# A change to a kernel

A Trainium2 kernel in Tile. Each change is traced through the code before it is run; then its result is given, and at the end why.

## The inputs

From the reference program:

~~~python
D_MODEL = 1024
BATCH = 1
SEQ = 256
DEPTH = 2
GRID_W = 64
CTX_LEN = 256
HEAD_DIM = 64
ATTN_BLOCK = 128
WINDOW = 128
ROPE_THETA = 10000.0
NORM_EPS = 1e-6
N_MOD = 9
N_BRANCHES = 3
D_FF = 2816
A_HEADS = 8
A_KV_HEADS = 2
B_HEADS = 8
B_KV_HEADS = 2
C_HEADS = 8
C_NOPE_DIM = 64
C_ROPE_DIM = 32
C_QK_DIM = C_NOPE_DIM + C_ROPE_DIM
C_V_DIM = 64
C_Q_RANK = 384
C_KV_RANK = 256
A_Q = A_HEADS * HEAD_DIM
A_KV = A_KV_HEADS * HEAD_DIM
B_Q = B_HEADS * HEAD_DIM
B_KV = B_KV_HEADS * HEAD_DIM
C_OUT = C_HEADS * C_V_DIM
KV_SPLITS = (A_KV, A_KV, B_KV, B_KV, C_KV_RANK, C_ROPE_DIM)
Q_SPLITS = (A_Q, B_Q, C_Q_RANK)
GATE_COLS = N_BRANCHES * D_MODEL
KV_COLS = sum(KV_SPLITS)
IN_COLS = KV_COLS + sum(Q_SPLITS) + GATE_COLS
kernel_name = "hybrid_gated_tri_attention_dit_block"
~~~

The reference program's inputs, by name, type and shape:

~~~text
x: float32 [1, 256, 1024]
c: float32 [1, 1024]
ctx: float32 [1, 256, 1024]
c_ctx: float32 [1024]
ada_w: float32 [2, 1024, 9216]
ada_b: float32 [2, 9216]
ffn1_norm: float32 [2, 1024]
ffn1_w_in: float32 [2, 1024, 5632]
ffn1_w_out: float32 [2, 2816, 1024]
mix_norm: float32 [2, 1024]
mix_w_in: float32 [2, 1024, 5280]
a_q_norm: float32 [2, 64]
a_k_norm: float32 [2, 64]
a_sink: float32 [2, 8]
b_q_norm: float32 [2, 64]
b_k_norm: float32 [2, 64]
c_q_lat_norm: float32 [2, 384]
c_w_uq: float32 [2, 384, 768]
c_kv_lat_norm: float32 [2, 256]
c_w_ukv: float32 [2, 256, 1024]
c_q_norm: float32 [2, 96]
c_k_norm: float32 [2, 96]
w_branch_a: float32 [2, 512, 1024]
w_branch_b: float32 [2, 512, 1024]
w_branch_c: float32 [2, 512, 1024]
mix_w_out: float32 [2, 1024, 1024]
ffn2_norm: float32 [2, 1024]
ffn2_w_in: float32 [2, 1024, 5632]
ffn2_w_out: float32 [2, 2816, 1024]
~~~

## The kernel

This version passes the check below. Parts that the changes do not touch are left out, as marked.

~~~python
from contextlib import ExitStack
import concourse.bass as bass
import concourse.tile as tile
from concourse import mybir
F32 = mybir.dt.float32
F32R = mybir.dt.float32r
AF = mybir.ActivationFunctionType
ALU = mybir.AluOpType
AX = mybir.AxisListType
PSUM = bass.MemoryType.PSUM
D = 1024
KD = 8
TX = 256
NT = 512
DEPTH = 2
# ... lines 16 to 19 left out
RW, WH, Q4 = 2, 8, 3
# ... lines 21 to 28 left out
HALF = (slice(0, 256), slice(256, 512))
G_AQ, G_AK, G_BQ, G_BK = 0, 128, 256, 384
G_CQ, G_CK = 512, 576
G_SINK = 640
# ... lines 33 to 40 left out
class Kernel:
# ... lines 42 to 53 left out
        self.first = None
        self.turns = -1
    def T(self, tag, shape, dt=F32, bufs=1):
        self.n += 1
        return self.sb.tile(shape, dt, name=f"{tag}_{self.n}", tag=tag, bufs=bufs)
    def P(self, tag, shape=(128, 512)):
        self.n += 1
        return self.ps.tile(list(shape), F32, name=f"p{tag}_{self.n}", tag=tag)
# ... lines 62 to 64 left out
    def small(self, tag, n):
        return self.T(tag, [128, n], bufs=4)
    def w(self, shape=(128, 512), dt=F32):
        return self.T("w", list(shape), dt, bufs=4)
    def pt(self, shape=(128, 512), dt=F32):
        return self.T("p", list(shape), dt, bufs=3)
# ... lines 71 to 76 left out
    def split(self, hi, lo, src, gain=None):
        if gain is None:
            self.nc.scalar.activation(out=hi, in_=src, func=AF.Copy)
            self.nc.vector.tensor_tensor(out=lo, in0=src, in1=hi.bitcast(F32), op=ALU.subtract)
        else:
            self.nc.scalar.activation(out=hi, in_=src, func=AF.Copy, scale=gain)
            self.nc.vector.scalar_tensor_tensor(
                out=lo, in0=src, scalar=gain, in1=hi.bitcast(F32), op0=ALU.mult, op1=ALU.subtract)
# ... lines 85 to 106 left out
    def fetch(self, name, at, n, part=512):
        nc = self.nc
        src = self.t[name][at]
        if name == "ffn_out":
            src = src.rearrange("p k m -> p (k m)")
        self.nchunk += 1
        if (self.start is not None or self.first) and self.nchunk % 2 == 0:
            raw = self.T("q4", [128, 1024], bufs=Q4)
            if self.start is not None:
                nc.gpsimd.tensor_copy(out=raw[0:1, 0:1], in_=self.start)
        else:
            raw = self.T("raw", [128, 1024], bufs=RW)
# ... lines 119 to 129 left out
        if self.late is None:
            nc.sync.dma_start(out=raw[:, :n], in_=src)
            for c in range(0, n, part):
                take(c)
        else:
            nc.sync.dma_start(out=raw[:, :512], in_=src[:, :512])
            take(0)
            self.late.append(second_half)
        return parts
    def block(self, parts, k):
        c = slice(k % 4 * 128, k % 4 * 128 + 128)
        return tuple(w[:, c] for w in parts[k // 4])
    def begin(self, ap):
        self.start = self.T("start", [1, 1], bufs=2)
        self.nc.gpsimd.tensor_copy(out=self.start, in_=ap.bitcast(F32))
    def setup(self):
# ... lines 146 to 150 left out
        nc.scalar.activation(out=self.cond[:, :, 0:2], in_=cin, func=AF.Silu)
        self.ident = cp.tile([128, 128], F32, name="ident")
        nc.sync.dma_start(out=self.ident, in_=t["ident"])
        self.identr = cp.tile([128, 128], F32R, name="identr")
        nc.vector.tensor_copy(out=self.identr, in_=self.ident)
# ... lines 156 to 166 left out
    def setup2(self, after):
        nc, t, cp = self.nc, self.t, self.cp
        mask = self.w((128, 256))
        nc.sync.dma_start(out=mask, in_=t["mask"])
        self.mask = cp.tile([128, 256], F32R, name="maskr")
        nc.vector.tensor_copy(out=self.mask, in_=mask)
        self.cs64 = cp.tile([128, 2, 2, 64], F32, name="cs64")
        nc.gpsimd.tensor_copy(out=self.cs64[0:1, 0, 0, 0:1], in_=after)
        nc.sync.dma_start(out=self.cs64, in_=t["cs64"])
        self.cs32 = cp.tile([128, 2, 2, 32], F32, name="cs32")
        nc.gpsimd.tensor_copy(out=self.cs32[0:1, 0, 0, 0:1], in_=after)
# ... lines 178 to 188 stand in the diff
        def load():
            n = len(raws)
            if n < len(todo):
                raw = self.T(("pth", "ptl")[n % 2], [128, D], bufs=2)
                nc.gpsimd.tensor_copy(out=raw[:, 0:1], in_=self.pace)
                nc.sync.dma_start(out=raw, in_=self.t["ada_t"][todo[n]])
                raws.append(raw)
        for _ in range(ADA_LOOK):
# ... lines 197 to 199 left out
        for l, m in mods:
            streams = 1 if l == DEPTH - 1 and m > 4 else 2
            o = self.mods[l][:, m]
            for j in range(KD):
                load()
                raw = raws[n]
                n += 1
                go = self.small("go", 1)
# ... lines 208 to 214 stand in the diff
            b = self.adab[:, l, m].unsqueeze(2).to_broadcast([128, KD, streams])
            nc.vector.tensor_tensor(out=o[:, :, :streams], in0=o[:, :, :streams], in1=b, op=ALU.add)
            self.set_gains(l, m, slice(0, KD), streams)
            yield
    def ada_product(self, acc, g, lhsT, rhs, first, last):
        g *= 32
        self.nc.tensor.matmul(acc[g:g + 32], lhsT=lhsT, rhs=rhs, start=first, stop=last, tile_position=(0, g))
    def ada_first(self, c, slots):
        acc = self.P("v", (128, 256))
        raws = []
        for k, raw in enumerate(slots):
            src = self.t["ada_w"][0, 0:2, k, :, c * 512:(c + 1) * 512]
            self.nc.sync.dma_start(out=raw.rearrange("p (m n) -> p m n", m=2), in_=src.rearrange("m p n -> p m n"))
        yield
        for k, raw in enumerate(slots):
            for g in range(4):
                self.ada_product(acc, g, self.cond[:, k], raw[:, g * 256:(g + 1) * 256], k == 0, k == KD - 1)
            yield
        yield from self.set_mods(acc, [(0, 0), (0, 1)], 4 * c, 2)
    def set_mods(self, acc, mods, k0, nj):
        nc = self.nc
        np_ = 64 * len(mods)
        ks = slice(k0, k0 + 2 * nj)
# ... lines 238 to 240 left out
        tr = self.P("v", (128, nj, 4, 32))
        for j in range(nj):
            nc.tensor.transpose(
                tr[:, j].rearrange("p g x -> p (g x)")[:, :np_], sb[:np_, j * 128:(j + 1) * 128], self.ident[:np_, :np_])
        for i, (l, m) in enumerate(mods):
            v = tr[:, :, 2 * i:2 * i + 2, 0:2].rearrange("p j g x -> p g j x")
            o = self.mods[l][:, m, ks]
            b = self.adab[:, l, m, ks].rearrange("p (c j) -> p c j", c=2).unsqueeze(3).to_broadcast([128, 2, nj, 2])
            nc.vector.tensor_tensor(out=o.rearrange("p (c j) x -> p c j x", c=2), in0=v, in1=b, op=ALU.add)
            self.set_gains(l, m, ks, 2)
        yield
    def set_gains(self, l, m, ks, streams):
        nc = self.nc
        o = self.mods[l][:, m, ks, :streams]
        n, which = divmod(m, 3)
        if which == 1:
            nc.vector.scalar_tensor_tensor(
                out=self.G[l][:, n, ks, :streams], in0=o, scalar=1.0,
                in1=self.gn[:, l, n, ks].unsqueeze(2).to_broadcast([128, ks.stop - ks.start, streams]),
                op0=ALU.add, op1=ALU.mult,
            )
        if which == 2:
            nc.vector.tensor_scalar(out=self.gate[l][:, n, ks, :streams], in0=o, scalar1=0.5, scalar2=None, op0=ALU.mult)
# ... lines 264 to 277 left out
    def sumsq(self, k, half):
        nc = self.nc
        src = self.x[k][:, HALF[half]]
# ... lines 281 to 289 left out
        self.hl = self.T("hl", [128, KD, NT], F32R)
    def norm(self, l, n, half, apply=True):
# ... lines 292 to 320 left out
        for _ in range(n):
            self.nc.tensor.matmul(out[:, :128], lhsT=self.ident, rhs=self.ident, start=True, stop=True)
    def modulate(self, l, n, half, k, R, v=None):
# ... lines 324 to 344 left out
    def add_x(self, l, n, d, half, acc, sq, old=None):
# ... lines 346 to 352 left out
    def col_product(self, wt, nk, rhs, acc, cols, ks=None):
# ... lines 354 to 357 left out
    def residual(self, l, n, weights, nk, rhs, halves, final, fill, after=None, old=None):
        self.need(l, 3 * n + 2)
        last = KD - 4 if final and len(halves) == 2 else KD
# ... lines 361 to 382 left out
        for half in halves if final else ():
# ... lines 384 to 405 left out
        for si, (t0, nt) in enumerate(SPLITS):
# ... lines 407 to 448 left out
    def tok_product(self, l, name, width, kc, raw, tts, tag=None):
# ... lines 450 to 452 left out
        for c in range(nch):
            nk = min(kc, KD - c * kc)
            chunks.append((c * kc, nk, self.chunk(name, (l, slice(None), slice(c * kc * width, (c * kc + nk) * width)), nk * width, width)))
        for p in range(0, len(tts), 2):
            pair = tts[p:p + 2]
# ... lines 458 to 473 left out
    def bc(self, ap, shape, axis):
        return ap.unsqueeze(axis).to_broadcast(shape)
    def rope_tables(self, l):
# ... lines 477 to 485 left out
        for c0, n, s in ((G_AQ, 128, 0.125), (G_BQ, 128, 0.125), (G_CQ, 64, 96.0 ** -0.5)):
# ... lines 487 to 489 left out
        for c0 in (G_CQ, G_CK):
            tb = self.T(f"tab{c0}", [128, 2, 2, 32])
            for cs in range(2):
                nc.gpsimd.tensor_tensor(
                    out=tb[:, :, cs], in0=self.cs32[:, :, cs],
                    in1=self.bc(g[:, c0 + 32 * cs:c0 + 32 + 32 * cs], [128, 2, 32], 1), op=ALU.mult)
            self.tab[c0] = tb
        self.nsink = self.T("nsink", [128, 8])
        nc.vector.tensor_scalar(out=self.nsink, in0=g[:, G_SINK:G_SINK + 8], scalar1=-1.0, scalar2=None, op0=ALU.mult)
    def rope_tables64(self, cols):
        g = self.gt
        for c0 in cols:
            tb = self.T(f"tab{c0 % 256}", [128, 2, 2, 64])
            for cs in range(2):
                self.nc.gpsimd.tensor_tensor(
                    out=tb[:, :, cs], in0=self.cs64[:, :, cs],
                    in1=self.bc(g[:, c0 + 64 * cs:c0 + 64 * cs + 64], [128, 2, 64], 1), op=ALU.mult)
            self.tab[c0] = tb
    def rope(self, t, tb, nh, nd, pool=False):
# ... lines 509 to 511 left out
        for a, b in ((0, hd), (hd, 0)):
            nc.gpsimd.tensor_tensor(
                out=sw[:, :, a:a + hd], in0=t[:, :, b:b + hd],
                in1=self.bc(tb[:, 1, a:a + hd], [128, nh, hd], 1), op=ALU.mult)
        eng = nc.gpsimd if pool else nc.vector
        eng.tensor_tensor(out=t, in0=t, in1=self.bc(tb[:, 0], [128, nh, nd], 1), op=ALU.mult)
        nc.vector.tensor_tensor(out=t, in0=t, in1=sw, op=ALU.add)
    def scale_heads(self, t, r, nh, nd):
        self.nc.vector.tensor_tensor(out=t, in0=t, in1=self.bc(r, [128, nh, nd], 2), op=ALU.mult)
    def gain_heads(self, t, c0, nh, nd):
        self.nc.vector.tensor_tensor(out=t, in0=t, in1=self.bc(self.gt[:, c0:c0 + nd], [128, nh, nd], 1), op=ALU.mult)
    def head_sumsq(self, t, nh, nd):
# ... lines 524 to 526 left out
        ss = self.small("ss", nh)
        nc.vector.tensor_reduce(out=ss, in_=sq, axis=AX.X, op=ALU.add)
        return ss
    def prep_heads(self, t, c0, tt, nh, rq=None):
        r = self.rsqrt_mean(self.head_sumsq(t, nh, 64), nh, 1.0 / 64, rq)
        if rq is None:
            self.scale_heads(t, r, nh, 64)
        if tt < 2:
            self.rope(t, self.tab[c0][:, tt], nh, 64, c0 == G_BQ)
# ... lines 536 to 545 stand in the diff
            self.rope_tables64((c0,))
# ... lines 547 to 665 stand in the diff
        self.at = 0
        for k in early:
            for f in preps[k]:
                f()
        lead()
        for i in range(min(depth, n)):
            fill()
            steps[i][0]()
        for j in range(n):
            self.at = j
# ... lines 676 to 680 left out
            steps[j][1]()
            if j + depth < n:
                steps[j + depth][0]()
            if j and steps[j - 1][2]:
                steps[j - 1][2]()
        self.at = n
        fill()
        if steps[-1][2]:
            steps[-1][2]()
    def up_product(self, lat, wts, nk, width, raw, tts):
        nc = self.nc
        for i, tt in enumerate(tts):
            acc = self.P("ds"[i % 2], (128, width))
            tk = slice(tt * 128, (tt + 1) * 128)
            for k in range(nk):
                hi, lo = wts[k]
                self.mm3(acc, (lat[0][k][:, tk], lat[1][k][:, tk]), (hi, lo), k == 0, k == nk - 1)
            if i % 2:
                nc.vector.tensor_copy(out=raw[:, tt], in_=acc)
            else:
                nc.scalar.activation(out=raw[:, tt], in_=acc, func=AF.Copy)
    def c_head(self, raw, h, tts, tag, out, gain=None):
        nc = self.nc
        cols = slice(0, len(tts) * 128)
        tr = self.P(tag)
        for tt in tts:
            nc.tensor.transpose(tr[:96, tt * 128:(tt + 1) * 128], raw[:, tt, h, 0:96], self.ident)
        self.split(out[0][:96, cols], out[1][:96, cols], tr[:96, cols], gain=gain)
    def latent_norm(self, l, raw, nd, c0, tts):
        nc = self.nc
        gain = self.pt((128, nd))
        nc.sync.dma_start(out=gain, in_=self.t["gains"][l, :, c0:c0 + nd])
        for tt in tts:
            src = raw[tt][:, :nd]
# ... lines 715 to 719 left out
    def latent_heads(self, raw, nd, tts, dst, between):
        cols = slice(0, len(tts) * 128)
        for k in range(nd // 128):
            tr = self.P("t")
            for tt in tts:
                self.nc.tensor.transpose(tr[:, tt * 128:(tt + 1) * 128], raw[tt][:, k * 128:(k + 1) * 128], self.ident)
            self.split(dst[0][k][:, cols], dst[1][k][:, cols], tr[:, cols])
            between()
    def rope_key(self, ckv):
# ... lines 729 to 731 left out
        for tt in range(4):
            kr = ckv[tt][:, 256:288]
            sq = self.w((128, 32))
            nc.scalar.activation(out=sq, in_=kr, func=AF.Square, accum_out=skr[:, tt:tt + 1])
# ... lines 736 to 740 left out
        nc.vector.tensor_scalar(out=skr, in0=skr, scalar1=1.0 / 96, scalar2=EPS, op0=ALU.mult, op1=ALU.add)
        return krg, skr
    def c_queries(self, l, qT, q, hf, qtts):
        wq = []
        for k0, nk in ((0, 2), (2, 1)):
            wq += self.chunk("w_uq", (l, hf, slice(None), slice(k0 * 384, (k0 + nk) * 384)), nk * 384, 384)
        self.up_product(qT, wq, 3, 384, q[:, :, 4 * hf:4 * hf + 4].rearrange("p t h d -> p t (h d)"), qtts)
    def c_keys(self, l, kvT, kv, hf):
        self.up_product(kvT, self.chunk("w_ukv", (l, hf), 1024), 2, 512,
                        kv.rearrange("p t h d -> p t (h d)"), range(4))
    def prep_c_keys(self, kv, skr, rk):
        nc = self.nc
        for tt in range(4):
            nope = kv[:, tt, :, 0:64]
            ss = self.head_sumsq(nope, 4, 64)
            v = self.small("v", 4)
            nc.vector.tensor_scalar(out=v, in0=ss, scalar1=1.0 / 96, scalar2=skr[:, tt:tt + 1], op0=ALU.mult, op1=ALU.add)
            self.scale_heads(nope, self.pow(v, 4, rk[:, tt]), 4, 64)
    def prep_c_queries(self, q, hf, qtts):
        for tt in qtts:
            src = q[:, tt]
            self.rsqrt_mean(self.head_sumsq(src, 4, 96), 4, 1.0 / 96, self.rq[2][:, tt, 4 * hf:4 * hf + 4])
            if tt < 2:
                self.rope(src[:, :, 64:96], self.tab[G_CQ][:, tt], 4, 32)
            else:
                self.gain_heads(src[:, :, 64:96], G_CQ, 4, 32)
    def mla(self, kvs, q, krg, rk, yc, qtts, halves, steps, preps, depth, done):
        nc = self.nc
        both = len(halves) == 2
        for h in range(8):
            hf, i = divmod(h, 4)
# ... lines 772 to 779 stand in the diff
            def prep(hf=hf, i=i, h=h, got=got):
                def pair():
                    c = self.T("q4", [128, 2, NT], F32R, bufs=Q4)
                    return [c[:, j] for j in range(2)]
                got["k"] = pair()
                got["q"] = pair() if both else [v[:, h, HALF[1]] for v in (self.hh, self.hl)]
                self.last_k = got["k"][0]
                self.c_head(kvs[hf], i, range(4), "t", got["k"])
                self.c_head(q, h, qtts, "v", got["q"], self.gc[:96, 2:3])
            n = len(steps)
            per = 3 if both else 2
            at = min(n - 2 * per + 1, n - depth - 1)
# ... lines 792 to 805 stand in the diff
            self.col_product(wt, nk, rhs, acc, cols, (k, k + 1))
            yield (cols.stop - cols.start) * 3 / 2400
    def gate_tanh(self, l, b, d, whole, out):
        g = self.P("d")
        yield from self.col_fill(self.chunk("w_gate", (l, d, b), 1024), KD, self.h_rhs(), g, whole)
        self.nc.scalar.activation(out=out, in_=g[:, whole], func=AF.Tanh, scale=0.5)
    def merge(self, l, b, y, m, whole, ready=lambda: True, ths=None, out=None):
        nc, t = self.nc, self.t
        for d in range(KD):
            if b == 0:
                th = m[d][:, whole]
            elif ths:
                th = ths[d][:, whole]
            else:
                th = self.T("th", [128, NT])[:, whole]
                yield from self.gate_tanh(l, b, d, whole, th)
# ... lines 822 to 824 left out
            p = self.P("d")
            yield from self.col_fill(self.chunk("w_br", (l, d, b), 512), 4, yr, p, whole)
            nc.vector.scalar_tensor_tensor(out=th, in0=th, scalar=1.0, in1=p[:, whole], op0=ALU.add, op1=ALU.mult)
            if b == 1:
                nc.gpsimd.tensor_tensor(out=m[d][:, whole], in0=m[d][:, whole], in1=th, op=ALU.add)
            if b == 2:
                nc.vector.tensor_tensor(out=th, in0=m[d][:, whole], in1=th, op=ALU.add)
                self.split(out[0][d][:, whole], out[1][d][:, whole], th)
# ... lines 833 to 842 left out
    def mixer(self, l, last, after):
        nc, t = self.nc, self.t
        self.start = None
        halves = (0,) if last else (0, 1)
        qtts = (0, 1) if last else (0, 1, 2, 3)
        whole = slice(0, 256 * len(halves))
        nh = 256 * len(halves)
        scale = len(halves)
        def drain(gen):
            for _ in gen:
# ... lines 853 to 855 left out
        self.rq = [self.T(f"rq{b}", [128, 4, 8]) for b in range(3)]
        g3 = self.raw4(512)
        gen = self.tok_product(l, "w_kv", 512, 2, g3, (0, 1, 2, 3))
        for i, _ in enumerate(gen):
# ... lines 860 to 868 left out
        aq = self.T("m3", [128, 4, 512])
        aq = [aq[:, tt] for tt in range(4)]
        drain(self.tok_product(l, "w_aq", 512, 2, aq, qtts))
        for tt in qtts:
# ... lines 873 to 877 left out
        bq, ckv, cq = [], [], []
        steps, preps = [], {}
        for half in halves:
            self.gqa(0, aq, G_AQ, half, y[0], steps, preps, depth)
        na = len(steps)
        def branch_b():
            y[1] += [self.T(f"m{i}", [128, 4, NT], F32R) for i in (3, 4)]
        preps[na - depth, 0] = [branch_b]
        for half in halves:
            self.gqa(1, bq, G_BQ, half, y[1], steps, preps, depth)
        ready, have, ths = [], [], []
        def fill():
            def gates(ds):
                for d in ds:
                    m.append(self.T(f"x{d}", [128, NT]))
# ... lines 893 to 896 left out
            self.K[1] = self.k_heads(g3, 1)
            self.rope_tables64((G_BQ,))
            bq.extend(self.raw4(512))
            yield from self.tok_product(l, "w_bq", 512, 2, bq, qtts, "d")
            left = list(qtts)
            for i, us in enumerate(gates(range(4, KD))):
                if left and i % 3 == 0:
                    tt = left.pop(0)
                    self.prep_heads(bq[tt].rearrange("p (h d) -> p h d", h=8), G_BQ, tt, 8, self.rq[1][:, tt])
                yield us
            early = []
            if last:
                early += [v[:, HALF[1]] for v in m]
                for d in range(KD):
                    yield from self.gate_tanh(l, 1, d, whole, early[d])
            yield from self.merge(l, 0, y[0], m, whole, lambda: self.at > na)
            c = self.T("m0", [128, 4, 384])
            cq.extend(c[:, tt] for tt in range(4))
            yield from self.tok_product(l, "w_cq", 384, 2, cq, qtts, "d")
            self.latent_norm(l, cq, 384, G_CQL, qtts)
            have.append(True)
            c = self.T("m1", [128, 4, 288])
            ckv.extend(c[:, tt] for tt in range(4))
            yield from self.tok_product(l, "w_ckv", 288, 3, ckv, (0, 1, 2, 3), "d")
            self.latent_norm(l, ckv, 256, G_CKVL, range(4))
            have.append(True)
            yield from self.merge(l, 1, y[1], m, whole, lambda: ready, early)
            for i in (3, 4):
                c = self.T(f"m{i}", [128, 4, NT])
                ths.extend(c[:, j] for j in range(4))
            for d in range(KD):
                yield from self.gate_tanh(l, 2, d, whole, ths[d][:, whole])
# ... lines 929 to 934 stand in the diff
        self.attention(steps, preps, lambda: fill(us["a"] if self.at < na else us["b"]), depth, lambda: fill(us["q"]))
        t3 = [self.T("q4", [128, 2, NT], F32R, bufs=Q4) for _ in range(3)]
        qT = [[t3[s][:, 0], t3[s][:, 1], t3[2][:, s]] for s in range(2)]
        while not have:
            fill(1.0)
        self.latent_heads(cq, 384, qtts, qT, lambda: fill(us["latent"]))
        while len(have) < 2:
# ... lines 942 to 949 stand in the diff
        self.c_queries(l, qT, q, 0, qtts)
        self.latent_heads(ckv, 256, range(4), kvT, lambda: fill(us["latent"]))
        fill(us["ups"])
        for hf in range(2):
            if hf:
                self.c_queries(l, qT, q, hf, qtts)
            kvs.append(self.T(f"m{hf}", [128, 4, 4, 128]))
            self.c_keys(l, kvT, kvs[hf], hf)
            self.prep_c_queries(q[:, :, 4 * hf:4 * hf + 4], hf, qtts)
# ... lines 959 to 974 stand in the diff
        self.begin(self.last_k[0:1, 0:1])
        fill(1e3)
        old = []
        for d in range(0, KD, 2):
            c = self.T(("pth", "ptl")[d // 2 % 2], [128, 2, NT], bufs=2)
            for j in range(2):
# ... lines 981 to 987 stand in the diff
            pass
        nc.scalar.activation(out=self.small("go", 1), in_=out[0][KD - 1][:, 0:1].bitcast(F32), func=AF.Silu)
        self.x = []
        def weights(d):
            self.x.append(self.T(f"x{d}", [128, NT]))
            return self.chunk("w_out", (l, d), 1024)
        self.residual(l, 1, weights, KD, out, halves, True, lambda n: None, after, old)
    def run(self):
        nc = self.nc
        self.setup()
        self.done = set()
# ... lines 999 to 1006 stand in the diff
        self.new_h()
        self.first, self.late = True, []
        self.ahead(4)
        first = self.ada_first(0, slots[0])
        next(first)
        rest = self.ada_first(1, slots[1])
        next(rest)
        late = [second_half(slots[1][4][0:1, 0:1]) for second_half in self.late]
        self.late = None
        norms = [self.norm(0, 0, half, False) for half in range(2)]
        xn = [self.T(tag, [128, NT], bufs=1 if tag == "th" else 3) for tag in ("vh", "vh", "vh", "th", "p", "p", "p")]
        xn = [v[:, h] for v in xn for h in HALF]
        xn = [xn[:KD], xn[KD:]]
        for half in (0, 1, 0, 1):
            next(first)
            R = next(norms[half])
            for v, x in zip(xn[half] if R else (), self.x):
                nc.vector.tensor_tensor(out=v, in0=x[:, HALF[half]], in1=R, op=ALU.mult)
        for _ in first:
# ... lines 1026 to 1029 left out
        def products(accs, rhs):
            self.begin(slots[1][-1][0:1, 0:1])
            for take in late:
                take()
            at = [1, 2, 3, 4, 5, 6, 7, 8, 8, 10]
            for n in range(KD * len(accs)):
                k, (acc, wt) = n // len(accs), accs[n % len(accs)]
                self.col_product(wt, KD, rhs, acc, slice(0, NT), (k, k + 1))
                while at and at[0] == n + 1:
                    at.pop(0)
                    next(rest)
                    if not at:
                        for kk in range(KD // 2, KD):
                            modulate(kk)
            self.setup2(slots[1][-1][0:1, 0:1])
        for k in range(KD // 2):
            modulate(k)
        self.first = products
# ... lines 1048 to 1053 left out
        def ffn(l, f, halves, after):
            self.steps = self.ada(pend[l, f]) if pend[l, f] else iter(())
            gap = PACE[l, f]
            done = [0]
            def fill(blocks):
                done[0] += blocks
                while done[0] >= gap > 0:
                    done[0] -= gap
                    next(self.steps, None)
            self.ffn(l, f, halves, fill, after)
            for _ in self.steps:
                pass
        for l in range(DEPTH):
            last = l == DEPTH - 1
            def then_norm(ll, n):
                def after(half):
# ... lines 1070 to 1072 left out
                    self.pending.append([0, self.norm(ll, n, half), ticks])
                return after
            ffn(l, 0, (0, 1), then_norm(l, 1))
            self.mixer(l, last, then_norm(l, 2))
            if last:
# ... lines 1078 to 1082 left out
def _layout(inputs):
    import numpy as np
    f = {k: np.asarray(v) for k, v in inputs.items()}
    f32 = np.float32
    o = {}
    o["x"] = np.concatenate([f["x"][0], f["ctx"][0]], 0).T.reshape(KD, 128, NT)
    o["cond"] = np.stack([f["c"][0], f["c_ctx"]], -1).reshape(KD, 128, 2).transpose(1, 0, 2)
    o["ada_w"] = f["ada_w"][:1].reshape(1, KD, 128, 9, D).transpose(0, 3, 1, 2, 4)[:, :2]
    o["ada_t"] = f["ada_w"].reshape(DEPTH, D, 9, KD, 128).transpose(0, 2, 3, 4, 1)
    o["condb"] = np.repeat(np.stack([f["c"][0], f["c_ctx"]])[None], 128, axis=0)
    o["ada_b"] = f["ada_b"].reshape(DEPTH, 9, KD, 128).transpose(3, 0, 1, 2)
    o["gnorm"] = np.stack([f["ffn1_norm"], f["mix_norm"], f["ffn2_norm"]], 1).reshape(DEPTH, 3, KD, 128).transpose(3, 0, 1, 2)
    w_in = np.stack([f["ffn1_w_in"], f["ffn2_w_in"]]).reshape(2, DEPTH, KD, 128, 2, NFF, 128)
    o["ffn_in"] = w_in.transpose(0, 1, 5, 4, 3, 2, 6).reshape(2, DEPTH, NFF, 2, 128, 1024)
    w_out = np.stack([f["ffn1_w_out"], f["ffn2_w_out"]]).reshape(2, DEPTH, NFF, 128, KD, 128)
    o["ffn_out"] = w_out.transpose(0, 1, 4, 3, 2, 5)
# ... lines 1099 to 1110 stand in the diff
    for n, c in cols.items():
        o[n] = mw[:, :, c].reshape(DEPTH, KD, 128, len(c)).transpose(0, 2, 1, 3).reshape(DEPTH, 128, KD * len(c))
    gw = mw[:, :, cq + 384:].reshape(DEPTH, KD, 128, 3, KD, 128)
    o["w_gate"] = gw.transpose(0, 4, 3, 2, 1, 5).reshape(DEPTH, KD, 3, 128, 1024)
    br = np.stack([f["w_branch_a"], f["w_branch_b"], f["w_branch_c"]], 1).reshape(DEPTH, 3, 2, 4, 64, KD, 128)
    o["w_br"] = br.transpose(0, 5, 1, 2, 4, 3, 6).reshape(DEPTH, KD, 3, 128, 512)
    wo = f["mix_w_out"].reshape(DEPTH, KD, 128, KD, 128)
    o["w_out"] = wo.transpose(0, 3, 2, 1, 4).reshape(DEPTH, KD, 128, 1024)
    p96 = np.concatenate([np.arange(64), 64 + p32])
    uq = f["c_w_uq"].reshape(DEPTH, 3, 128, 2, 4, 96)[..., p96]
    o["w_uq"] = uq.transpose(0, 3, 2, 1, 4, 5).reshape(DEPTH, 2, 128, 3 * 384)
    ukv = f["c_w_ukv"].reshape(DEPTH, 2, 128, 2, 512)
    o["w_ukv"] = ukv.transpose(0, 3, 2, 1, 4).reshape(DEPTH, 2, 128, 1024)
    row = []
    for n in ("a_q_norm", "a_k_norm", "b_q_norm", "b_k_norm"):
        g = f[n][:, p64]
        row += [g, np.roll(g, 32, axis=1)]
# ... lines 1128 to 1134 stand in the diff
    col = ([aq, aq], [bq, bq], [f["c_q_norm"][:, :64], one], [f["c_k_norm"][:, :64], one])
    o["gcol"] = np.stack([np.concatenate(c, 1) for c in col], -1)
    o["ident"] = np.eye(128, dtype=f32)
    q, k = np.arange(128)[:, None], np.arange(128)[None, :]
    o["mask"] = np.concatenate([np.where(k <= q, 0, NEG), np.where(k >= q, 0, NEG)], 1).astype(f32)
    for n, dim in (("cs64", 64), ("cs32", 32)):
        nf = dim // 4
        inv = f32(10000.0) ** (-np.arange(nf, dtype=f32) / f32(nf))
        tok = np.arange(TX)
        rr, cc = (tok // 64).astype(f32), (tok % 64).astype(f32)
        ang = np.concatenate([rr[:, None] * inv, cc[:, None] * inv], 1).astype(f32)
        c, s = np.cos(ang).astype(f32), np.sin(ang).astype(f32)
        tb = np.stack([np.concatenate([c, c], 1), np.concatenate([-s, s], 1)], 1)
        o[n] = tb.reshape(2, 128, 2, dim).transpose(1, 0, 2, 3)
    return {k: np.ascontiguousarray(v) for k, v in o.items()}
def body(tc, t, out):
    with ExitStack() as ctx:
        ctx.enter_context(tc.manual_schedule(engines={mybir.EngineType.PE}))
        first = Kernel(ctx, Nothing(), Nothing(), Nothing())
        first.run()
        Kernel(ctx, tc, t, out, first.used).run()
def kernel(**inputs):
    import numpy as np
# ... lines 1158 to 1167 left out
    return np.ascontiguousarray(y.reshape(D, TX).T)[None]
~~~

## The check

Each version is built for the chip and then run in the instruction-level simulator with its race detector on. The run must end, and the outputs must be finite and agree with the reference within bounds. A version can fail by a data race, a semaphore race, a deadlock, NaN or inf, wrong values, a read of memory that it has not written, or a refusal by the build. The simulator fills memory that was never written with NaN and refuses most reads of bytes that still belong to an earlier tile. Tile gives a tile its slot at its first write; tiles of one tag take their slots in the order in which the code first writes them, while other ready work may be reordered; a deadlock over slots is found when the kernel is built.

## Change 1, to the kernel above

~~~diff
--- before.py
+++ after.py
@@ -178,11 +178,11 @@
         nc.sync.dma_start(out=self.cs32, in_=t["cs32"])
     def ada(self, mods):
         nc = self.nc
-        cb = self.T("m5", [128, 2, D])
-        for i in range(2):
-            nc.gpsimd.tensor_copy(out=cb[:, i, 0:1], in_=self.pace)
-        nc.sync.dma_start(out=cb, in_=self.t["condb"])
-        nc.scalar.activation(out=cb, in_=cb, func=AF.Silu)
+        cb = [self.T("m5", [128, D], bufs=2) for _ in range(2)]
+        for i, c in enumerate(cb):
+            nc.gpsimd.tensor_copy(out=c[:, 0:1], in_=self.pace)
+            nc.sync.dma_start(out=c, in_=self.t["condb"][:, i])
+            nc.scalar.activation(out=c, in_=c, func=AF.Silu)
         junk = self.T("m6", [128, 2, D])
         todo = [(l, m, j) for l, m in mods for j in range(KD)]
         raws = []
@@ -208,7 +208,7 @@
                 nc.gpsimd.tensor_scalar(out=go, in0=self.pace, scalar1=1.0, scalar2=1.0, op0=ALU.min, op1=ALU.max)
                 for i in range(streams):
                     nc.vector.scalar_tensor_tensor(
-                        out=junk[:, i], in0=raw, scalar=go, in1=cb[:, i], op0=ALU.mult, op1=ALU.mult,
+                        out=junk[:, i], in0=raw, scalar=go, in1=cb[i], op0=ALU.mult, op1=ALU.mult,
                         accum_out=o[:, j, i:i + 1])
                 if j < KD - 1:
                     yield
@@ -536,10 +536,10 @@
         elif rq is None:
             self.gain_heads(t, c0, nh, 64)
     def prep_v(self, raw):
-        V = self.V = self.T("m6", [128, 4, 4, 128], F32R)
+        self.V = self.T("m6", [128, 4, 4, 64])
         for tt in range(4):
             v = raw[tt][:, 256:512].rearrange("p (h d) -> p h d", h=4)
-            self.split(V[:, tt, :, 0:64], V[:, tt, :, 64:128], v)
+            self.nc.scalar.activation(out=self.V[:, tt], in_=v, func=AF.Copy)
     def prep_k(self, raw, b):
         c0 = (G_AK, G_BK)[b]
         if b:
@@ -547,119 +547,158 @@
         for tt in range(4):
             self.prep_heads(raw[tt][:, b * 128:(b + 1) * 128].rearrange("p (h d) -> p h d", h=2), c0, tt, 2)
     def k_heads(self, raw, b):
-        nc = self.nc
-        K = self.T(f"m{4 + b}", [128, 2, 2, NT], F32R)
+        K = self.T("m4", [128, 2, NT], F32R) if b == 0 else self.kb
         tr = self.P("t")
         for tt in range(4):
-            nc.tensor.transpose(tr[:, tt * 128:(tt + 1) * 128], raw[tt][:, b * 128:(b + 1) * 128], self.ident)
-        for kv in range(2):
-            src = tr[kv * 64:kv * 64 + 64]
-            at = slice(kv * 64, kv * 64 + 64)
-            for o in (kv, 1 - kv):
-                nc.scalar.activation(out=K[o * 64:o * 64 + 64, 0, kv], in_=src, func=AF.Copy)
-            for o in range(2):
-                nc.vector.tensor_tensor(out=K[o * 64:o * 64 + 64, 1, kv], in0=src, in1=K[at, 0, kv].bitcast(F32), op=ALU.subtract)
+            self.nc.tensor.transpose(tr[:, tt * 128:(tt + 1) * 128], raw[tt][:, b * 128:(b + 1) * 128], self.ident)
+        self.split(K[:, 0], K[:, 1], tr)
         return K
     def q_heads(self, raw, c0, half, g):
-        nc = self.nc
         tr = self.P("t")
         for p in range(2):
             for j in range(2):
-                c = (4 * g + 2 * p) * 64
-                nc.tensor.transpose(tr[:, (2 * p + j) * 128:(2 * p + j + 1) * 128], raw[2 * half + j][:, c:c + 128], self.ident)
+                c = (2 * g + p) * 128
+                self.nc.tensor.transpose(
+                    tr[:, (2 * p + j) * 128:(2 * p + j + 1) * 128], raw[2 * half + j][:, c:c + 128], self.ident)
         q = self.T("q4", [128, 2, 2, 256], F32R, bufs=Q4)
-        for e in range(2):
-            a, o = slice(64 * e, 64 * e + 64), slice(64 - 64 * e, 128 - 64 * e)
-            src = tr[a].rearrange("p (h q) -> p h q", h=2)
-            self.split(q[a, :, e], q[o, :, e], src, gain=self.gc[a, c0 // 256:c0 // 256 + 1] if half else None)
+        self.split(q[:, 0], q[:, 1], tr.rearrange("p (h q) -> p h q", h=2),
+                   gain=self.gc[:, c0 // 256:c0 // 256 + 1] if half else None)
         return q
-    def attend(self, b, head, half, lhs, rhs, V, y, done=None):
-        nc = self.nc
-        sink = head if b == 0 else None
-        mask = b == 0 and half == 0
+    def exps(self, n, p, s, r, nm, den):
+        for i in range(n):
+            self.nc.scalar.activation(
+                out=p[:, i], in_=s[:, i], func=AF.Exp, scale=r[:, i:i + 1], bias=nm[:, i:i + 1], accum_out=den[:, i:i + 1])
+    def transposed(self, PT, p, qts, nk):
+        w = 128 * len(qts)
+        tr = self.P("t", (128, nk, w))
+        for i in range(len(qts)):
+            for kt in range(nk):
+                self.nc.tensor.transpose(tr[:, kt, i * 128:(i + 1) * 128], p[:, i, kt * 128:(kt + 1) * 128], self.ident)
+        self.nc.scalar.activation(out=PT, in_=tr, func=AF.Copy)
+    def values(self, outs, V, PT, nk):
+        for kt in range(nk):
+            for e, o in enumerate(outs):
+                self.nc.tensor.matmul(o, lhsT=V(e, kt), rhs=PT(e, kt), start=(kt == 0), stop=(kt == nk - 1), tile_position=(0, 64 * e))
+    def attend_pair(self, b, pair, half, q, K, V, y):
+        nc = self.nc
+        ks = slice(0, 512) if half == 0 else slice(256, 512)
+        nk = 4 if half == 0 else 2
+        at = slice(2 * pair, 2 * pair + 2)
+        state = {}
+        def first(qts):
+            n, w = len(qts), 512 // len(qts)
+            s = [self.P("s", (128, n, w)) for _ in range(2)]
+            for i, qt in enumerate(qts):
+                for a, c in ((0, 0), (0, 1), (1, 0)):
+                    for e in range(2):
+                        nc.tensor.matmul(
+                            s[e][:, i], lhsT=q(e, qt)[a], rhs=K(e)[c][:, ks], start=(a + c == 0),
+                            stop=(a == 1 and not (b == 0 and half == 0)), tile_position=(64 * e, 0))
+            if b == 0 and half == 0:
+                qt = qts[0]
+                c = slice(128, 256) if qt == 0 else slice(0, 128)
+                for e in range(2):
+                    nc.tensor.matmul(s[e][:, 0, c], lhsT=self.identr, rhs=self.mask[:, qt * 128:(qt + 1) * 128], start=False, stop=True)
+            self.npair += 1
+            if self.npair % 2:
+                p = [self.ring[:, e] for e in range(2)]
+            else:
+                p = [self.pt() for _ in range(2)]
+            p = state[qts] = [v.rearrange("p (n w) -> p n w", n=n) for v in p]
+            r = self.rq[b][:, 2 * half + qts[0]:2 * half + qts[0] + n, at].rearrange("p n e -> p e n")
+            nm = self.small("nm", 2 * n).rearrange("p (e n) -> p e n", e=2)
+            den = self.small("den", 2 * n).rearrange("p (e n) -> p e n", e=2)
+            for e in range(2):
+                nc.vector.tensor_reduce(out=nm[:, e], in_=s[e], axis=AX.X, op=ALU.max, negate=True)
+            nc.vector.tensor_tensor(out=nm, in0=nm, in1=r, op=ALU.mult)
+            if b == 0:
+                nc.vector.tensor_tensor(out=nm, in0=nm, in1=self.bc(self.nsink[:, at], [128, 2, n], 2), op=ALU.min)
+            for e in range(2):
+                self.exps(n, p[e], s[e], r[:, e], nm[:, e], den[:, e])
+            if b == 0:
+                es = self.small("es", 2 * n).rearrange("p (e n) -> p e n", e=2)
+                for e in range(2):
+                    sink = G_SINK + 2 * pair + e
+                    nc.scalar.activation(out=es[:, e], in_=nm[:, e], func=AF.Exp, bias=self.gt[:, sink:sink + 1])
+                nc.vector.tensor_tensor(out=den, in0=den, in1=es, op=ALU.add)
+            rd = self.small("rd", 2 * n).rearrange("p (e n) -> p e n", e=2)
+            nc.vector.reciprocal(out=rd, in_=den)
+            for e in range(2):
+                for i in range(n):
+                    nc.gpsimd.tensor_scalar(out=p[e][:, i], in0=p[e][:, i], scalar1=rd[:, e, i:i + 1], scalar2=1.0, op0=ALU.mult, op1=ALU.mult)
+        def second(qts, e):
+            if e == 0:
+                state["PT"] = self.T("pth", [128, 2, nk, 512 // nk], bufs=2)
+            self.transposed(state["PT"][:, e], state[qts][e], qts, nk)
+        def third(qts):
+            if qts[0] == 0:
+                state["o"] = self.P("v", (128, 256))
+            o, PT = state["o"], state["PT"]
+            c = slice(qts[0] * 128, (qts[-1] + 1) * 128)
+            self.values([o[64 * e:64 * e + 64, c] for e in range(2)], V, lambda e, kt: PT[:, e, kt], nk)
+            if qts[-1] == 1:
+                self.split(*y(), o)
+        steps = []
+        for qts in ((0,), (1,)) if half == 0 else ((0, 1),):
+            steps.append((lambda qts=qts: first(qts), lambda qts=qts: second(qts, 0), None))
+            steps.append((lambda: None, lambda qts=qts: second(qts, 1), lambda qts=qts: third(qts)))
+        return steps
+    def attend(self, head, half, q, K, V, y, done=None):
+        nc = self.nc
         ks = slice(0, 512) if half == 0 else slice(256, 512)
         nk = 4 if half == 0 else 2
         PT, p = [], {}
-        def scores(s, qt):
-            ops = lhs(qt)
-            for i, (a, b) in enumerate(zip(ops, rhs())):
-                nc.tensor.matmul(s, lhsT=a, rhs=b[:, ks], start=(i == 0), stop=(i == len(ops) - 1 and not mask))
-            if mask:
-                c = slice(128, 256) if qt == 0 else slice(0, 128)
-                nc.tensor.matmul(s[:, c], lhsT=self.identr, rhs=self.mask[:, qt * 128:(qt + 1) * 128], start=False, stop=True)
-        def softmax(s, p, r, n):
-            nm = self.small("nm", n)
-            nc.vector.tensor_reduce(out=nm, in_=s, axis=AX.X, op=ALU.max, negate=True)
-            low = None if sink is None else self.nsink[:, sink:sink + 1]
-            if n == 1 and sink is not None:
-                nc.vector.tensor_scalar(out=nm, in0=nm, scalar1=r, scalar2=low, op0=ALU.mult, op1=ALU.min)
-            else:
-                nc.vector.tensor_tensor(out=nm, in0=nm, in1=r, op=ALU.mult)
-                if sink is not None:
-                    nc.vector.tensor_scalar(out=nm, in0=nm, scalar1=low, scalar2=None, op0=ALU.min)
-            den = self.small("den", n)
-            for i in range(n):
-                nc.scalar.activation(
-                    out=p[:, i], in_=s[:, i], func=AF.Exp, scale=r[:, i:i + 1], bias=nm[:, i:i + 1], accum_out=den[:, i:i + 1])
-            if sink is not None:
-                es = self.small("es", n)
-                nc.scalar.activation(out=es, in_=nm, func=AF.Exp, bias=self.gt[:, G_SINK + sink:G_SINK + sink + 1])
-                nc.vector.tensor_tensor(out=den, in0=den, in1=es, op=ALU.add)
-            rd = self.small("rd", n)
-            nc.vector.reciprocal(out=rd, in_=den)
-            for i in range(n):
-                nc.gpsimd.tensor_scalar(out=p[:, i], in0=p[:, i], scalar1=rd[:, i:i + 1], scalar2=1.0, op0=ALU.mult, op1=ALU.mult)
         def first(qts):
             n, w = len(qts), 512 // len(qts)
             s = self.P("s", (128, n, w))
             for i, qt in enumerate(qts):
-                scores(s[:, i], qt)
+                for a, c in ((0, 0), (0, 1), (1, 0)):
+                    nc.tensor.matmul(s[:, i], lhsT=q(qt)[a], rhs=K()[c][:, ks], start=(a + c == 0), stop=(a == 1))
             p[qts] = self.pt((128, n, w))
-            t0 = 2 * half + qts[0]
-            softmax(s, p[qts], self.rq[b][:, t0:t0 + n, head], n)
+            r = self.rq[2][:, 2 * half + qts[0]:2 * half + qts[0] + n, head]
+            nm = self.small("nm", n)
+            nc.vector.tensor_reduce(out=nm, in_=s, axis=AX.X, op=ALU.max, negate=True)
+            nc.vector.tensor_tensor(out=nm, in0=nm, in1=r, op=ALU.mult)
+            den = self.small("den", n)
+            self.exps(n, p[qts], s, r, nm, den)
+            rd = self.small("rd", n)
+            nc.vector.reciprocal(out=rd, in_=den)
+            for i in range(n):
+                nc.gpsimd.tensor_scalar(out=p[qts][:, i], in0=p[qts][:, i], scalar1=rd[:, i:i + 1], scalar2=1.0, op0=ALU.mult, op1=ALU.mult)
         def second(qts):
             if not PT:
-                PT.extend(self.T(tag, [128, nk, 256], F32R, bufs=2) for tag in ("pth", "ptl"))
-            w = 128 * len(qts)
-            tr = self.P("t", (128, nk, w))
-            for i in range(len(qts)):
-                for kt in range(nk):
-                    nc.tensor.transpose(tr[:, kt, i * 128:(i + 1) * 128], p[qts][:, i, kt * 128:(kt + 1) * 128], self.ident)
-            q = slice(qts[0] * 128, qts[0] * 128 + w)
-            self.split(PT[0][:, :, q], PT[1][:, :, q], tr)
+                PT.append(self.T("pth", [128, nk, 256], bufs=2))
+            c = slice(qts[0] * 128, (qts[-1] + 1) * 128)
+            self.transposed(PT[0][:, :, c], p[qts], qts, nk)
         def third():
-            o = self.P("v", (128, 256))
-            for kt in range(nk):
-                v = V(kt + 4 - nk)
-                nc.tensor.matmul(o, lhsT=v, rhs=PT[0][:, kt], start=(kt == 0), stop=False)
-                nc.tensor.matmul(o, lhsT=v, rhs=PT[1][:, kt], start=False, stop=(kt == nk - 1))
+            o = self.P("v", (128, 128))
+            outs = [o[64 * e:64 * e + 64] for e in range(2)]
+            self.values(outs, lambda e, kt: V(kt), lambda e, kt: PT[0][:, kt, e * 128:(e + 1) * 128], nk)
             dst = y()
-            if len(dst) == 1:
-                tmp = self.T("yt", [64, 256], bufs=2)
-                nc.scalar.activation(out=tmp, in_=o[64:128], func=AF.Copy)
-                nc.vector.tensor_tensor(out=dst[0], in0=o[0:64], in1=tmp, op=ALU.add)
-            else:
-                p0 = dst[0].start_partition()
-                rest = self.T("yt", [128, 256], bufs=2)[p0:p0 + 64]
-                nc.scalar.activation(out=dst[0], in_=o[0:64], func=AF.Copy)
-                nc.vector.tensor_tensor(out=rest, in0=o[0:64], in1=dst[0].bitcast(F32), op=ALU.subtract)
-                nc.vector.tensor_tensor(out=dst[1], in0=o[64:128], in1=rest, op=ALU.add)
+            for e, v in enumerate(outs):
+                c = slice(e * 128, (e + 1) * 128)
+                if len(dst) == 1:
+                    nc.scalar.activation(out=dst[0][:, c], in_=v, func=AF.Copy)
+                else:
+                    self.split(dst[0][:, c], dst[1][:, c], v)
             if done:
                 done()
         groups = ((0,), (1,)) if half == 0 else ((0, 1),)
-        return [(lambda q=q: first(q), lambda q=q: second(q), third if q is groups[-1] else None) for q in groups]
+        return [(lambda g=g: first(g), lambda g=g: second(g), third if g is groups[-1] else None) for g in groups]
+    def block_of(self, v, i):
+        return v[i] if isinstance(v, list) else v[:, i]
     def gqa(self, b, raw, c0, half, y, steps, preps, depth):
         for g in range(2):
             q = []
             preps.setdefault((len(steps) - depth - 2, 0), []).append(lambda q=q, g=g: q.append(self.q_heads(raw, c0, half, g)))
-            for i in range(4):
-                steps += self.attend(
-                    b, 4 * g + i, half,
-                    lambda qt, q=q, i=i: [q[0][:, i // 2, i % 2, qt * 128:(qt + 1) * 128]] * 2,
-                    lambda g=g: (self.K[b][:, 0, g], self.K[b][:, 1, g]),
-                    lambda kt, g=g: self.V[:, kt, 2 * b + g],
-                    lambda g=g, i=i: [v[g * 64:g * 64 + 64, i, HALF[half]] for v in y],
-                )
+            for i in range(2):
+                def queries(e, qt, q=q, i=i):
+                    return [q[0][64 * e:64 * e + 64, s, i, qt * 128:(qt + 1) * 128] for s in range(2)]
+                steps += self.attend_pair(
+                    b, 2 * g + i, half, queries,
+                    lambda e: [self.K[b][64 * e:64 * e + 64, s] for s in range(2)],
+                    lambda e, kt: self.V[:, kt, 2 * b + e],
+                    lambda g=g, i=i: [v[:, 2 * g + i, HALF[half]] for v in y])
     def attention(self, steps, preps, fill, depth, lead=lambda: None):
         n = len(steps)
         early = sorted(k for k in preps if k[0] < 0)
@@ -772,8 +811,8 @@
             got = {}
             def prep_v(hf=hf, i=i, got=got):
                 th = not both and i == 3
-                V = got["V"] = self.T("th" if th else "vh", [128, 4, 128], F32R, bufs=1 if th else 3)
-                self.split(V[:, :, 0:64], V[:, :, 64:128], kvs[hf][:, :, i, 64:128])
+                V = got["V"] = self.T("th" if th else "vh", [128, 4, 64], bufs=1 if th else 3)
+                nc.scalar.activation(out=V, in_=kvs[hf][:, :, i, 64:128], func=AF.Copy)
             def prep_k(hf=hf, i=i):
                 nc.vector.tensor_tensor(
                     out=kvs[hf][:, :, i, 64:96], in0=krg, in1=self.bc(rk[:, hf, :, i], [128, 4, 32], 2), op=ALU.mult)
@@ -792,14 +831,13 @@
             preps.setdefault((at, 0), []).extend([prep_v, prep_k])
             preps.setdefault((n - depth - 1, 1), []).append(prep)
             for half in halves:
-                def lhs(qt, half=half, got=got):
+                def queries(qt, half=half, got=got):
                     c = slice(256 * half + qt * 128, 256 * half + (qt + 1) * 128)
-                    q = got["q"]
-                    return [q[0][:96, c], q[0][:96, c], q[1][:96, c]]
+                    return [v[:96, c] for v in got["q"]]
                 last = both and half and hf and i
-                steps += self.attend(2, h, half, lhs, lambda got=got: [got["k"][j][:96] for j in (0, 1, 0)],
+                steps += self.attend(h, half, queries, lambda got=got: [v[:96] for v in got["k"]],
                                      lambda kt, got=got: got["V"][:, kt],
-                                     lambda hf=hf, i=i, half=half: [v[64 * hf:64 * hf + 64, i, HALF[half]] for v in yc],
+                                     lambda hf=hf, i=i, half=half: [self.block_of(v, i)[64 * hf:64 * hf + 64, HALF[half]] for v in yc],
                                      done=(lambda i=i: done(i)) if last else None)
     def col_fill(self, wt, nk, rhs, acc, cols):
         for k in range(nk):
@@ -929,6 +967,8 @@
         us = FILLS[l]
         fill = self.filler(fill())
         self.K = [None, None]
+        self.npair = 0
+        self.kb, self.ring = (self.T("m5", [128, 2, NT], dt, bufs=2) for dt in (F32R, F32))
         fill(us["keys"])
         self.K[0] = self.k_heads(g3, 0)
         fill(us["start"] - us["keys"])
@@ -942,8 +982,8 @@
             fill(5.0)
         ready.append(True)
         krg, skr = self.rope_key(ckv)
-        kvT = self.T("m5", [128, 2, 2, NT], F32R)
-        kvT = [[kvT[:, s, k] for k in range(2)] for s in range(2)]
+        kvT = [self.T("m5", [128, 2, NT], F32R, bufs=2) for _ in range(2)]
+        kvT = [[v[:, k] for k in range(2)] for v in kvT]
         rk = self.T("rk", [128, 2, 4, 4])
         q = self.T("m6", [128, 4, 8, 96])
         kvs = []
@@ -959,16 +999,16 @@
             self.prep_c_keys(kvs[hf], skr, rk[:, hf])
         fill(us["c0"])
         if last:
-            yc = self.T("m5", [128, 4, NT], F32R)
-            hl = yc = [yc[:, :, h] for h in HALF]
+            hl = yc = [self.T("m5", [128, 4, 256], F32R, bufs=2) for _ in range(2)]
         else:
-            yc = [self.T("m5", [128, 4, NT])]
+            c = [self.T("m5", [128, 2, NT], bufs=2) for _ in range(2)]
+            yc = [[c[i // 2][:, i % 2] for i in range(4)]]
             hl = []
         def done(i):
             if not hl:
                 hl.extend(self.T(f"m{j}", [128, 4, NT], F32R) for j in (0, 1))
-                self.split(hl[0][:, 0], hl[1][:, 0], yc[0][:, 0])
-            self.split(hl[0][:, i], hl[1][:, i], yc[0][:, i])
+                self.split(hl[0][:, 0], hl[1][:, 0], yc[0][0])
+            self.split(hl[0][:, i], hl[1][:, i], yc[0][i])
         steps, preps = [], {}
         self.mla(kvs, q, krg, rk, yc, qtts, halves, steps, preps, DEPTH_C[l], done)
         self.attention(steps, preps, lambda: fill(us["c"]), DEPTH_C[l])
@@ -981,7 +1021,8 @@
                 nc.sync.dma_start(out=c[:, j, :nh], in_=xd[d + j][:, :nh])
                 old.append(c[:, j])
         out = [[self.T("vh", [128, NT], F32R, bufs=3) for _ in range(3)] + [self.T("th", [128, NT], F32R)], []]
-        for v, tag, n, bufs in ((out[0], "m0" if last else "m5", 4, 1), (out[1], "m6", 6, 1), (out[1], "q4", 2, Q4)):
+        firsts = ((out[0], "m0", 4, 1),) if last else ((out[0], "m5", 2, 2), (out[0], "m5", 2, 2))
+        for v, tag, n, bufs in (*firsts, (out[1], "m6", 6, 1), (out[1], "q4", 2, Q4)):
             c = self.T(tag, [128, n, NT], F32R, bufs=bufs)
             v += [c[:, j] for j in range(n)]
         for _ in self.merge(l, 2, hl, m, whole, ths=ths, out=out):
@@ -999,8 +1040,11 @@
         self.load_x()
         slots = []
         for i in (6, 5, 4, 3, 1, 0):
-            c = self.T(f"m{i}", [128, 2, 1024])
-            slots += [c[:, j] for j in range(2)]
+            if i == 5:
+                slots += [self.T("m5", [128, 1024], bufs=2) for _ in range(2)]
+            else:
+                c = self.T(f"m{i}", [128, 2, 1024])
+                slots += [c[:, j] for j in range(2)]
         for tag in ("pth", "ptl"):
             slots += [self.T(tag, [128, 1024], bufs=2) for _ in range(2)]
         slots = slots[:KD], slots[KD:]
@@ -1099,12 +1143,14 @@
     p64 = np.concatenate([np.arange(0, 64, 2), np.arange(1, 64, 2)])
     p32 = np.concatenate([np.arange(0, 32, 2), np.arange(1, 32, 2)])
     heads = lambda n: np.concatenate([h * 64 + p64 for h in range(n)])
+    pairs = [0, 4, 1, 5, 2, 6, 3, 7]
+    queries = np.concatenate([h * 64 + p64 for h in pairs])
     mw = f["mix_w_in"]
     ak, av, bk, bv, ckv, ckr, aq, bq, cq = np.cumsum([0, 128, 128, 128, 128, 256, 32, 512, 512])
     cols = {
         "w_kv": np.concatenate([ak + heads(2), bk + heads(2), av + np.arange(128), bv + np.arange(128)]),
-        "w_aq": aq + heads(8),
-        "w_bq": bq + heads(8),
+        "w_aq": aq + queries,
+        "w_bq": bq + queries,
         "w_ckv": np.concatenate([ckv + np.arange(256), ckr + p32]),
         "w_cq": cq + np.arange(384),
     }
@@ -1128,7 +1174,7 @@
     for n in ("c_q_norm", "c_k_norm"):
         g = f[n][:, p96]
         row += [g[:, 64:], np.roll(g[:, 64:], 16, axis=1)]
-    row += [f["a_sink"], f["c_q_lat_norm"], f["c_kv_lat_norm"]]
+    row += [f["a_sink"][:, pairs], f["c_q_lat_norm"], f["c_kv_lat_norm"]]
     o["gains"] = np.repeat(np.concatenate(row, 1)[:, None, :], 128, axis=1)
     one = np.ones((DEPTH, 64), f32)
     aq, bq = f["a_q_norm"][:, p64], f["b_q_norm"][:, p64]
~~~

### Trace

1. The hunks in order:
 - `ada`: `cb` becomes two `m5` tiles `[128, D]` with `bufs=2`, and the product reads `cb[i]`.
 - `prep_v`: `V` in `m6` becomes F32 `[128, 4, 4, 64]`, without the low part.
 - `k_heads`, `q_heads`: K is one `[128, 2, NT]` (in `m4`, or `self.kb` in `m5`), and q holds high and low over 128 partitions.
 - New `exps`, `transposed`, `values` and `attend_pair`. `attend` is rewritten for branch C.
 - `gqa` builds two pairs per group in place of four heads.
 - `mla`: V is F32 `[128, 4, 64]`, with new `queries` and the `block_of` destination.
 - `mixer`: `kb`, `ring`, `kvT`, `yc` and `out[0]` are spread over two `m5` slots.
 - `run`: the `m5` slots are split.
 - `_layout`: query heads and sinks are ordered by `pairs`.

2. `ada`. Each `m5` tile is 1024 × 4 = 4096 bytes, so two slots hold what the single 8192-byte tile held. `t["condb"][:, i]` is `[128, D]`, like `c`. Does `cb[i]` have a writer before its read? Yes: the pace copy, the DMA and the in-place Silu, all on `c`. Closed.

3. `run` slots. The order 6, 5, 4, 3 gives 2+2+2+2 = 8 = `KD`, so `slots[0]` and `slots[1]` divide as before and `slots[1][4]` is still the first `pth` tile. Closed.

4. `prep_v`. `v` is `[128, 4, 64]` and so is `self.V[:, tt]`. Columns 256:512 hold `av` and then `bv`, so index `2 * b + e` picks kv head e of branch b. Closed.

5. `k_heads` and `q_heads`. `tr` has kv head 0 on partitions 0-63 and kv head 1 on 64-127. With `pairs = [0, 4, 1, 5, ...]`, block `c = (2g+p) * 128` holds heads 2g+p and 4+2g+p, so partitions 64e belong to kv head e. The sinks are permuted likewise, and `rq` is computed from the permuted columns. The shapes in `split` agree: `[128, 2, 256]` for q and `[128, 512]` for K. Closed.

6. Scores in `attend_pair`. The two matmuls use row tiles 0 and 64. Could they meet in one PSUM bank? The Trainium skill's PSUM page says that different row tiles may not access one bank at the same time. `s = [self.P("s", (128, n, w)) for _ in range(2)]` gives each e a tile of 2 KiB, and PSUM tiles are padded to a bank, so the banks differ. For n = 2 the group for i = 0 is complete before i = 1 starts. Closed.

7. The PSUM output of `values`. `o[0:64]` and `o[64:128]` share a bank but lie in different quadrants, as column tiles 0 and 64. The skill's PSUM page treats groups in different quadrants as independent. The second query tile's `start` clears bits only after the first tile's sums are complete. Closed.

8. The life of `PT` across steps. In half 0, `attend_pair` appends for one pair:
 - step 0: `first((0,))`, `second((0,), 0)`, None
 - step 1: nothing, `second((0,), 1)`, `third((0,))`
 - step 2: `first((1,))`, `second((1,), 0)`, None
 - step 3: nothing, `second((1,), 1)`, `third((1,))`
 Is `state["PT"]` still the tile of `(0,)` when `third((0,))` runs? The loop in `attention` calls `steps[j][1]()`, then `steps[j + depth][0]()`, then `steps[j - 1][2]()`.
 - j = 0: `second((0,), 0)` sets `state["PT"]` to tile A and writes A[:, 0].
 - j = 1: `second((0,), 1)` writes A[:, 1]. `steps[0][2]` is None.
 - j = 2: `second((1,), 0)` meets `if e == 0: state["PT"] = self.T("pth", ...)`, so the entry is now tile B, and B[:, 0] is written. Then `steps[1][2]()` is `third((0,))`, whose line `o, PT = state["o"], state["PT"]` takes B.
 - In `third((0,))`, `values` reads `PT[:, e, kt]` for e = 0 and e = 1. B[:, 1] is written only at j = 3.
 Tile A is never read by `values`.

9. Could any order repair that? The read of B[:, 1] is traced before its write, so no dependency makes it wait for one, and PE keeps program order under `manual_schedule`. At kt = 0, e = 0 the matmul reads written but wrong probabilities; the next, e = 1, reads B[:, 1, 0], where nothing of this tile has been written. The `pth` slots earlier held `slots` tiles, so the bytes are an earlier tile's. The omitted lines 676-680 lie between setting `self.at` and `steps[j][1]()`. The two calls that matter are printed after them, and `state` is local to the pair. The value of `depth` does not enter this order.

10. The next pair has its own `state`, so `third((1,))` at j = 4 takes B correctly. In half 1 there is one group and no replacement. In `attend`, `if not PT` keeps one tile for both groups. The fault is confined to half 0 of branches A and B, starting with the first pair of layer 0.

11. V index in half 1. The removed line was `v = V(kt + 4 - nk)`. Now `values` calls `V(e, kt)` with kt in 0..1 while `ks = slice(256, 512)`. Both `self.V[:, kt, 2 * b + e]` and `got["V"][:, kt]` then give token tiles 0 and 1 instead of 2 and 3. Context queries weight the image values: a second fault, with finite wrong values, met later.

12. Ring reuse. Pairs k and k+2 of one parity share `ring`. With `depth` 2 or 3, `first` of k+2 is traced after `second(k, 1)`. A depth of 4 would overwrite `ring[:, 1]` too early. The value is in a left-out line, so this stays undecided and the verdict does not need it.

13. `m5` in `mixer`. `kb` and `ring` are last read in branch B's attention, and `kvT` comes after it. `yc` and then `out[0]` each take two tiles in turn. Each tile is at most 4096 bytes. No cyclic wait appears. `block_of` handles both the list form and the tile form of `yc`.

14. Operands for the build. `nm`, `den` and `rd` are `[128, 2, n]`, and the scale and bias slices are `[128, 1]`. `values` uses F32 for both operands, as `ada_product` does. Each VectorE instruction has at most one PSUM input. No refusal shows.

15. Ranking. The replaced `state["PT"]` is met first, at j = 2 of the first attention in layer 0, and is certain on every schedule. The missing V offset would give wrong values only later. The forecast is a refused read of bytes in the new `pth` tile that its own writer has not yet reached.

Verdict before the run: it reads memory that it has not written, or goes out of bounds (chance of passing: 2 in 100).

### Result

The version read memory that it had not written, or went out of bounds.

~~~text
RuntimeError: Attempt to read data for sbuf tensor pth_917_4413 (id: 834) accessed memory that's potentially conflicting with
  - pth_606_3028 (line 58, 
~~~

## Trying a fix

Steps 8 and 9 found it: `pth_917` is the second group's tile, read before its e = 1 half is written. Its slot held `pth_606`; the message is cut after line 58, in `T`. Each group needs its own `PT` entry. Step 11's lost V offset belongs in `values`, serving all branches.

~~~diff
--- before.py
+++ after.py
@@ -579,5 +579,5 @@
         for kt in range(nk):
             for e, o in enumerate(outs):
-                self.nc.tensor.matmul(o, lhsT=V(e, kt), rhs=PT(e, kt), start=(kt == 0), stop=(kt == nk - 1), tile_position=(0, 64 * e))
+                self.nc.tensor.matmul(o, lhsT=V(e, kt + 4 - nk), rhs=PT(e, kt), start=(kt == 0), stop=(kt == nk - 1), tile_position=(0, 64 * e))
     def attend_pair(self, b, pair, half, q, K, V, y):
         nc = self.nc
@@ -629,10 +629,10 @@
         def second(qts, e):
             if e == 0:
-                state["PT"] = self.T("pth", [128, 2, nk, 512 // nk], bufs=2)
-            self.transposed(state["PT"][:, e], state[qts][e], qts, nk)
+                state["PT", qts] = self.T("pth", [128, 2, nk, 512 // nk], bufs=2)
+            self.transposed(state["PT", qts][:, e], state[qts][e], qts, nk)
         def third(qts):
             if qts[0] == 0:
                 state["o"] = self.P("v", (128, 256))
-            o, PT = state["o"], state["PT"]
+            o, PT = state["o"], state["PT", qts]
             c = slice(qts[0] * 128, (qts[-1] + 1) * 128)
             self.values([o[64 * e:64 * e + 64, c] for e in range(2)], V, lambda e, kt: PT[:, e, kt], nk)
~~~

`third((0,))` now reads tile A, complete after j = 1, while B fills the other of the two `pth` slots. The next pair's tile is written at j = 4, after A's last read is traced, so no slot cycle appears. With four key tiles the V offset is 0, with two it is 2. The hidden depth, and with it the reuse of `ring`, and the full-array mask matmul after row-tiled scores remain risks; a pass is more likely than not. Chance of passing: 75 in 100.

The patched version passed the check.

The run confirms that per-group `PT` entries remove the refused read, and that the result with the offset agrees with the reference; neither hunk was run alone, and the patched version was not run on a chip. The patch cures the fault: each `third` multiplies its own group's probabilities. It gives up nothing of the change, since the pair scheme and both `pth` slots stay. The mask matmul feared in the forecast passed as written.

## Why change 1 failed

The rule that decides the case is the check's own: most reads of bytes that still belong to an earlier tile are refused, and the matmul's read in `values` is one of them. Before the change, `if not PT` kept one pair of tiles, high and low, per head and half for both query groups, and `third` ran only after the last group, so no lookup could meet a replaced tile.

The second fault's rule is that values must cover the same tokens as the scores. Keys from `slice(256, 512)` need V tiles 2 and 3, which `v = V(kt + 4 - nk)` supplied.

A chip would be harmed too: by the call order alone, output for query tile 0 is built from query tile 1's probabilities for e = 0 and from stale bytes for e = 1. Nothing orders the later write before the read, and the Trainium skill's PSUM page says matmuls start and complete in program order (not run).

The trace in hindsight. The forecast was right, for the right cause. Step 8 decided it by unrolling j = 0 to 2, and step 9 gave the first bad operand.

Step 13 is false for the last layer: "`yc` and then `out[0]` each take two tiles in turn". There `firsts` is `((out[0], "m0", 4, 1),)`, one `m0` tile of 4 × 512 × 4 = 8192 bytes; only `yc` takes two `m5` tiles.

Step 11's second fault is real in the code; the patched version cures it with `V(e, kt + 4 - nk)`, and its wrong values were not run alone. Step 12 is loose in "Pairs k and k+2": `self.npair` goes up in each call of `first`, so the calls for groups k and k+2 share `ring`, and in half 0 these belong to neighbouring pairs. Its bound on `depth` holds for groups, and it rested on the left-out `depth`. The patched version keeps the choice by `self.npair % 2`, so its pass speaks against a depth of 4 in branches A and B, though the value stays unseen. Step 14's no-refusal reading is settled by the result.

To carry over. When several pipelined steps share a dictionary entry that a later group's stage replaces, unroll the driver's call order and check that each late stage looks up its own group's tile. When a shared helper replaces a loop, check that index offsets such as `kt + 4 - nk` were carried over.
